# A change to a kernel

A Trainium2 kernel in Tile. Each change is traced through the code before it is run; then its result is given, and at the end why.

## The inputs

From the reference program:

~~~python
D_MODEL = 1024
BATCH = 1
SEQ = 512
DEPTH = 1
MIX_WIDTH = D_MODEL
CONV_WIDTH = MIX_WIDTH // 2
CONV_GROUPS = 8
CONV_K = 3
RET_WIDTH = MIX_WIDTH - CONV_WIDTH
RET_HEADS = 4
RET_HEAD_DIM = RET_WIDTH // RET_HEADS
RET_CHUNK = 128
ROPE_BASE = 10000.0
D_FF = 4 * D_MODEL
NORM_EPS = 1e-6
IN_COLS = 3 * CONV_WIDTH + 4 * RET_WIDTH
HEAD_DIM = 64
N_FOX_HEADS = 8
N_DSA_HEADS = 8
N_IDX_HEADS = 4
IDX_DIM = 64
TOPK_MAX = 256
Q_BLOCK = 128
N_BUCKETS = 32
MAX_DISTANCE = 128
D_FF_2 = 4 * D_MODEL
EPS = 1e-6
FOX_W = N_FOX_HEADS * HEAD_DIM
DSA_W = N_DSA_HEADS * HEAD_DIM
SPLIT_SIZES = [
    FOX_W, FOX_W, FOX_W,
    N_FOX_HEADS,
    DSA_W, DSA_W, DSA_W,
    N_IDX_HEADS * IDX_DIM,
    IDX_DIM,
    N_IDX_HEADS,
    D_MODEL, D_MODEL,
]
D_IN = int(sum(SPLIT_SIZES))
SPLIT_POINTS = [int(v) for v in np.cumsum(SPLIT_SIZES)[:-1]]
_drawn_inputs = setup_inputs
def setup_inputs(seed=0):
    out = dict(first_inputs(seed))
    for name, value in second_inputs(seed + 1).items():
        if name != "x":
            out[name + "_2"] = value
    return out
def setup_inputs(seed=0):
    import zlib
    import numpy as np
    out = dict(_drawn_inputs(seed))
    spreads = {}
    factors = {'ret_norm_g': 2.887,
     'g_norm1_2': 5.156,
     'b_forget_2': 7.234,
     'g_norm2_2': 3.928,
     'g_final_2': 2.906}
    for name, (base, spread) in spreads.items():
        noise = np.random.default_rng([zlib.crc32(name.encode()), seed]).standard_normal(out[name].shape)
        drawn = base * np.exp(spread * noise) if base else spread * noise
        out[name] = __import__('jax').numpy.asarray(drawn.astype(out[name].dtype))
    for name, factor in factors.items():
        out[name] = (out[name] * factor).astype(out[name].dtype)
    return out
~~~

## The kernel

This version passes the check below. Parts that the changes do not touch are left out, as marked.

~~~python
import numpy as np
import concourse.bass as bass
from concourse import mybir
F32 = mybir.dt.float32
F32R = mybir.dt.float32r
AF = mybir.ActivationFunctionType
OP = mybir.AluOpType
AX = mybir.AxisListType
S = 512
D = 1024
NT = S // 128
KT = D // 128
EPS = 1e-6
NEG = -1.0e30
LOWEST = -3.0e38
# ... lines 16 to 21 stand in the diff
for _n, _c in VECS:
    VOFF[_n] = _o
    _o += _c
NV = _o
def weight_groups():
    g = []
    def full(key, w, c0, n, r0=0):
        for j in range(n):
            g.append(((key, j), w, r0, 8, c0 + 256 * j, 256))
    full("rq", "w_in", 1536, 2)
    full("rk", "w_in", 2048, 2)
    full("rv", "w_in", 2560, 2)
    full("rg", "w_in", 3072, 2)
    for half in range(2):
        for key, c0 in (("cc", 512), ("ch", 1024), ("cb", 0)):
            g.append(((key, half), "w_in", 0, 8, c0 + 256 * half, 256))
    full("wo", "w_out", 0, 4)
    for up, down in (((0, 1), 0), ((2,), 1), ((3,), 2), ((), 3)):
        for c in up:
            full("up%d" % c, "w_up", 1024 * c, 4)
        full("dn%d" % down, "w_down", 0, 4, 1024 * down)
    full("qi", "w_in_2", 3080, 1)
    for j in range(2):
        g.append((("qf", j), "w_in_2", 0, 8, 256 * j, 256))
        g.append((("kf", j), "w_in_2", 0, 8, 512 + 256 * j, 256))
        g.append((("vf", j), "w_in_2", 0, 8, 1024 + 256 * j, 256))
    full("qd", "w_in_2", 1544, 2)
    full("kd", "w_in_2", 2056, 2)
    full("vd", "w_in_2", 2568, 2)
    full("gf", "w_in_2", 3404, 4)
    for j in range(2):
        g.append((("bf", j), "w_branch_fox_2", 0, 4, 512 * j, 512))
    full("gd", "w_in_2", 4428, 4)
    for j in range(2):
        g.append((("bd", j), "w_branch_dsa_2", 0, 4, 512 * j, 512))
    full("wo2", "w_out_2", 0, 4)
    for up, down in (((0, 1), 0), ((2,), 1), ((3,), 2), ((), 3)):
        for c in up:
            full("m%d" % c, "w_mlp1_2", 1024 * c, 4)
        for hf in range(2):
            for kk in range(2):
                g.append((("o%d" % down, 2 * hf + kk), "w_mlp2_2", 1024 * down + 512 * kk, 4, 512 * hf, 512))
# ... lines 64 to 66 left out
def laid_out(inp):
    f = {k: np.asarray(v) for k, v in inp.items()}
    out = {}
    x = f["x"].reshape(S, D)
    out["x_t"] = x.T.reshape(KT, 128, S).transpose(1, 0, 2)
    k = shape_constants()
    vecs = np.concatenate([f[n].reshape(-1, 128) for n, _ in VECS], 0).T
    out["consts"] = np.concatenate([vecs] + [k.pop(n) for n in ("k_ident", "k_mask", "k_ind")], 1)
    out.update(k)
    w = np.empty((len(GROUPS), 128, 2048), np.float32)
    for j, (_, name, r0, nk, c0, nc_) in enumerate(GROUPS):
        w[j] = f[name][r0:r0 + 128 * nk, c0:c0 + nc_].reshape(nk, 128, nc_).transpose(1, 0, 2).reshape(128, 2048)
    out["wts"] = w
    sm = np.zeros((8, 128, 128), np.float32)
    wi2 = f["w_in_2"].reshape(8, 128, -1)
    sm[:, :, 0:68] = wi2[:, :, 3336:3404]
    sm[:, :, 96:104] = wi2[:, :, 1536:1544]
    out["wsmall"] = sm.transpose(1, 0, 2)
# ... lines 85 to 88 left out
def shape_constants():
    half = 64
    inv = (1.0 / (10000.0 ** (np.arange(half) / half)).astype(np.float32)).astype(np.float32)
    ang = (np.arange(S, dtype=np.float32)[:, None] * inv[None, :]).astype(np.float32)
# ... lines 93 to 95 left out
    x = np.arange(S)[None, :] - np.arange(128)[:, None]
    dec = []
    for h in range(4):
        g = np.log(1.0 - 2.0 ** (-5.0 - h))
        dec.append(np.where(x >= 0, np.exp(g * np.maximum(x, 0)), 0.0) * 128 ** -0.5)
# ... lines 101 to 113 left out
def dap(ap, off, dims):
    return bass.AP(tensor=ap.tensor, offset=ap.offset + off, ap=dims)
class Kern:
# ... lines 117 to 122 left out
    def S8(self, shape, dt=F32, name="s8t"):
        return self.s8.tile(shape, dt, tag="s8", name=name)
    def act(self, nk, dt, name):
        aps = []
        for t0 in range(0, nk, 4):
            t = self.S8([128, min(4, nk - t0), S], dt, name)
            aps += [t[:, j, :] for j in range(min(4, nk - t0))]
        return aps
    def W5(self, name, dt=F32, n=S):
        return self.wk.tile([128, n], dt, tag="w5", name=name)
    def X4(self, name, n=D):
        return self.wk.tile([128, n], F32, tag="x4", bufs=3, name=name)
    def P(self, tag, name):
        return self.ps.tile([128, S], F32, tag=tag, bufs={"M": 3, "A": 2, "B": 2, "C": 1}[tag], name=name)
    def small(self, n, name):
        return self.sm.tile([128, n], F32, tag="sm", name=name)
# ... lines 139 to 146 left out
    def wdma(self, j):
# ... lines 148 to 150 left out
        if GROUPS[j][0] == ("qi", 0):
            raw = self.S8([128, nk, ncol], F32, "raw")
        else:
            raw = self.wp.tile([128, nk, ncol], F32, tag="raw", bufs=2, name="raw")
        self.nc.sync.dma_start(raw, self.I["wts"][j].rearrange("p (k c) -> p k c", k=nk))
        self.gdma[j] = raw
    def wsplit(self, j, part, parts=2, by_k=False):
# ... lines 158 to 163 left out
        if j not in self.gsplit:
            if GROUPS[j][0] in (("rq", 0), ("qi", 0), ("m0", 0), ("m0", 1)):
                hi, lo = (self.S8([128, nk, ncol], F32R, "wqi") for _ in range(2))
            else:
                hi = self.wp.tile([128, nk, ncol], F32R, tag="whi", bufs=2, name="whi")
                lo = self.wp.tile([128, nk, ncol], F32R, tag="wlo", bufs=2, name="wlo")
            self.gsplit[j] = (hi, lo, set())
        hi, lo, done = self.gsplit[j]
        if (part, parts) in done:
            return
        done.add((part, parts))
        if by_k:
            ks = slice(part * nk // parts, (part + 1) * nk // parts)
            a, b, c = raw[:, ks, :], hi[:, ks, :], lo[:, ks, :]
        else:
            cs = slice(part * ncol // parts, (part + 1) * ncol // parts)
# ... lines 180 to 191 left out
        mm(ps, lh, rh, start=start, stop=False)
        mm(ps, lh, rl, start=False, stop=False)
        mm(ps, ll, rh, start=False, stop=stop)
    def tiles_T(self, cols, xh, xl, ts=slice(0, S), ks=None, part=(True, True), pss=None):
# ... lines 196 to 198 left out
        if pss is None:
            pss = [self.P(self.banks.pop(0) if self.banks else "M" if j < 3 else "C", "mmps")[:, :n]
                   for j in range(len(cols))]
        for k in ks:
            for ps, (hi, lo, m) in zip(pss, cols):
                cs = slice(m * 128, (m + 1) * 128)
# ... lines 205 to 207 left out
    def tile_N(self, ps, hi, lo, i, xh, xl, k0=0, nk=8, start=True, stop=True):
        mm = self.nc.tensor.matmul
        ts = slice(i * 128, (i + 1) * 128)
# ... lines 211 to 260 left out
    def rstd(self, dst, ss, n, width, bias=EPS):
        ms = self.small(width, "ms")
        if isinstance(bias, float):
            self.nc.vector.tensor_scalar(ms, ss, 1.0 / n, bias, op0=OP.mult, op1=OP.add)
        else:
            self.nc.vector.scalar_tensor_tensor(ms, ss, 1.0 / n, bias, op0=OP.mult, op1=OP.add)
        self.nc.gpsimd.tensor_tensor(dst, ms, self.mhalf[:, :width], op=OP.pow)
    def colsum(self, ps1, sq, i):
        self.nc.tensor.matmul(ps1, sq[:, i * 128:(i + 1) * 128], self.ones[:, 0:1], start=True, stop=True)
    def hilo(self, hi, lo, src, scale=None):
        nc = self.nc
        if scale is None:
            nc.scalar.activation(hi, src, AF.Copy)
            nc.vector.tensor_tensor(lo, src, hi.bitcast(F32), op=OP.subtract)
        else:
            nc.scalar.mul(hi, src, scale)
            nc.vector.scalar_tensor_tensor(lo, src, scale, hi.bitcast(F32), op0=OP.mult, op1=OP.subtract)
    def bcast_cols(self, cols, tag, name):
        ps = self.P(tag, name)
        for i in range(cols.shape[1]):
            self.nc.tensor.transpose(ps[:, i * 128:(i + 1) * 128], cols[:, i:i + 1].to_broadcast([128, 128]),
                                     self.ident)
        return ps[:, :128 * cols.shape[1]]
    def norm_apply(self, items):
        nc = self.nc
        last = None
        for hi, lo, src, g, rB, shift in items:
            t = self.W5("na")[:, :src.shape[1]]
            nc.vector.scalar_tensor_tensor(t, src, g, rB, op0=OP.mult, op1=OP.mult)
            nc.scalar.activation(hi, t, AF.Identity, bias=shift)
# ... lines 291 to 295 left out
    def start(self):
# ... lines 297 to 303 left out
        if WARM:
            ps = self.P("A", "wu")
            for _ in range(WARM):
                nc.tensor.matmul(ps[:, :128], self.ones, self.ones, start=True, stop=True)
        C = cp.tile([128, NV + 258], F32, name="C")
        nc.gpsimd.dma_start(C, I["consts"])
        self.V, self.ident = C[:, :NV], C[:, NV:NV + 128]
        self.mask, self.ind = C[:, NV + 128:NV + 256], C[:, NV + 256:NV + 258]
        self.ht = [self.S8([128, 4, S], F32, "hT") for _ in range(2)]
        self.h = [self.ht[k // 4][:, k % 4, :] for k in range(KT)]
        raw, parts = [], []
        for g in range(2):
            raw.append(self.wp.tile([128, 8, 256], F32, tag="raw", bufs=2, name="raw"))
            parts.append(I["wts"][g].rearrange("p (k c) -> p k c", k=8))
            self.gdma[g] = raw[g]
        chunks = ((0, 1), (1, 2), (2, 4), (4, 6), (6, 8))
        for a, b in chunks:
            nc.sync.dma_start(raw[0][:, a:b, :], parts[0][:, a:b, :])
            nc.sync.dma_start(self.ht[a // 4][:, a % 4:a % 4 + b - a, :], I["x_t"][:, a:b, :])
            nc.sync.dma_start(raw[1][:, a:b, :], parts[1][:, a:b, :])
        self.rope = self.S8([128, 2, S], F32, "rope")
        nc.sync.dma_start(self.rope, I["k_rope"].rearrange("p (a s) -> p a s", a=2))
        ssq = self.W5("ssq1")
# ... lines 327 to 329 left out
        def square(k):
            if k == 0:
                nc.scalar.activation(ssq, self.h[k], AF.Square)
            else:
                sq = self.W5("sq1")
                nc.scalar.activation(sq, self.h[k], AF.Square)
                self.later(lambda: nc.vector.tensor_tensor(ssq, sq, ssq, op=OP.add))
        for a, b in chunks:
            for k in range(a, b):
                self.hilo(uh[k], ul[k], self.h[k], self.col("norm1_g", k))
# ... lines 340 to 356 left out
    def stats1(self, ssq):
        nc, cp = self.nc, self.cp
        self.rs, self.rsh = cp.tile([128, 4], F32, name="rs1"), cp.tile([128, 4], F32, name="rsh1")
        ps = self.P("A", "st1")
        for i in range(NT):
# ... lines 362 to 364 left out
    def spread_rstd1(self):
        nc = self.nc
        pb = self.bcast_cols(self.rs, "A", "rB")
        self.rB, self.rBB = self.W5("rB"), self.W5("rBB")
        for a in range(2):
            nc.vector.tensor_tensor(self.rope[:, a, :], pb, self.rope[:, a, :], op=OP.mult)
        nc.scalar.copy(self.rB, pb)
        nc.vector.tensor_tensor(self.rBB, self.rB, self.rB, op=OP.mult)
    def l1_inproj(self, pss0):
# ... lines 374 to 376 left out
        self.rv = self.S8([128, NT, S], F32, "rv")
        self.G = self.S8([128, NT, S], F32, "G")
        self.yh, self.yl = self.act(8, F32R, "yh"), self.act(8, F32R, "yl")
        self.dec = self.S8([128, 4, S], F32, "dec")
        prod, cv = {}, {}
        rg = {}
        def late_loads():
            nc.gpsimd.dma_start(self.dec, self.I["k_dec"].rearrange("p (h s) -> p h s", h=4))
            rg["b"] = self.W5("rgb")
            nc.gpsimd.dma_start(rg["b"], dap(self.I["ret_norm_g"], 0, [[0, 128], [1, S]]))
        def ev_rope(dst):
            def ev(m, ps):
                t1, t2 = self.W5("rp1"), self.W5("rp2")
                nc.scalar.copy(t2[0:64], ps[64:128])
                nc.scalar.copy(t2[64:128], ps[0:64])
                nc.vector.tensor_tensor(t1, ps, cosT, op=OP.mult)
                nc.vector.tensor_tensor(t2, t2, sinT, op=OP.mult)
                nc.vector.tensor_tensor(dst[m], t1, t2, op=OP.add)
# ... lines 395 to 402 left out
        def ev_g(g):
            def ev(b, ps):
                cs = slice(g * 256, (g + 1) * 256)
                for t in range(2):
                    i = 2 * b + t
                    p = ps[:, 256 * t:256 * t + 256]
                    w = self.W5("th", n=256)
                    nc.scalar.activation(w, p, AF.Tanh, scale=self.rsh[:, i:i + 1])
# ... lines 411 to 414 left out
        def ev_cc(j, ps):
            t = self.W5("cp", n=S + 2)
# ... lines 417 to 419 left out
        def ev_ch(j, ps):
            t = prod.pop(j)
            nc.vector.tensor_tensor(t[:, 2:], ps, t[:, 2:], op=OP.mult)
            c = self.W5("cv")
            nc.vector.tensor_scalar(c, t[:, 0:S], self.col("conv_w", j), None, op0=OP.mult)
            nc.vector.scalar_tensor_tensor(c, t[:, 1:S + 1], self.col("conv_w", 4 + j), c, op0=OP.mult, op1=OP.add)
            nc.vector.scalar_tensor_tensor(c, t[:, 2:S + 2], self.col("conv_w", 8 + j), c, op0=OP.mult, op1=OP.add)
# ... lines 427 to 429 left out
        def ev_cb(j, ps):
            y = cv[j]
            nc.vector.tensor_tensor(y, ps, y, op=OP.mult)
            csq[j] = self.W5("csq")
            nc.scalar.activation(csq[j], y, AF.Square)
        def conv_norm(j):
            y = cv.pop(j)
            sq = csq.pop(j)
            pst = self.P("A", "cst")
            for i in range(NT):
# ... lines 440 to 443 left out
            rw = self.W5("crw")
            nc.vector.tensor_copy(rw.rearrange("p (a b) -> p a b", a=8), rs.unsqueeze(2).to_broadcast([128, 8, 64]))
            yield
            pb = self.P("A", "cb")
            for i in range(NT):
                nc.tensor.transpose(pb[:, i * 128:(i + 1) * 128], rw[:, i * 128:(i + 1) * 128], self.ident)
            nc.vector.scalar_tensor_tensor(y, pb, self.col("conv_norm_g", j), y, op0=OP.mult, op1=OP.mult)
            self.hilo(self.yh[j], self.yl[j], y)
            yield
        def ret(h):
            pts = self.S8([128, 1280], F32, "rpt")
            offs, pss, o = [], [], 0
            for j in range(NT):
                w = S - 128 * j
                if j < 3:
                    pf, c = self.P("A" if j < 2 else "B", "rs"), 0
                else:
                    c = 256
                pss.append(pf[:, c:c + w])
                nc.tensor.matmul(pss[j], self.rk[h][:, 128 * j:128 * j + 128], self.rq[h][:, 128 * j:],
                                 start=True, stop=True)
                offs.append(o)
                o += w
            for j in range(NT):
                w = S - 128 * j
                nc.vector.tensor_tensor(pts[:, offs[j]:offs[j] + w], pss[j], self.dec[:, h, :w], op=OP.mult)
            yield
            po = self.P("C", "ro")
            for i in range(NT):
                for j in range(i + 1):
                    c = offs[j] + (i - j) * 128
                    nc.tensor.matmul(po[:, i * 128:(i + 1) * 128], pts[:, c:c + 128],
                                     self.rv[:, j, h * 128:(h + 1) * 128], start=(j == 0), stop=(j == i))
            osb, y = self.W5("ro_sb"), self.W5("ry")
            ss, rs = self.small(4, "rss"), self.small(4, "rrs")
            nc.scalar.activation(osb, po, AF.Square)
            nc.vector.tensor_reduce(ss, osb.rearrange("p (i e) -> p i e", i=NT), axis=AX.X, op=OP.add)
            self.rstd(rs, ss, 128, 4)
            yield
            for i in range(NT):
                cs = slice(i * 128, (i + 1) * 128)
                nc.vector.scalar_tensor_tensor(y[:, cs], po[:, cs], rs[:, i:i + 1],
                                               self.G[:, i, h * 128:(h + 1) * 128], op0=OP.mult, op1=OP.mult)
            yield
            pt = self.P("B", "ryT")
            for i in range(NT):
                nc.tensor.transpose(pt[:, i * 128:(i + 1) * 128], y[:, i * 128:(i + 1) * 128], self.ident)
            self.hilo(self.yh[4 + h], self.yl[4 + h], pt)
# ... lines 492 to 502 left out
        def plan(g, *slots):
            for n in slots:
                side.setdefault(n, []).append(lambda: next(g))
# ... lines 506 to 509 left out
        side.setdefault(5, []).append(late_loads)
        hi, lo = self.group(("rk", 0))
        evq, evk = ev_rope(self.rq), ev_rope(self.rk)
        k0 = self.tiles_T([(hi, lo, 0)], self.uh, self.ul, ks=[0, 1, 2], part=(True, False), pss=[self.P("B", "mmps")])
# ... lines 514 to 517 left out
        k1 = self.tiles_T([(hi, lo, 1)], self.uh, self.ul, pss=[self.P("B", "mmps")])
# ... lines 519 to 528 left out
    def ada_start(self):
        self.cB = self.X4("cB")
        self.nc.gpsimd.dma_start(self.cB, dap(self.I["c_2"], 0, [[0, 128], [1, D]]))
# ... lines 532 to 534 left out
    def ada_load(self, j):
        if j < 48:
            self.adaw[j] = self.X4("adaw")
            self.nc.gpsimd.dma_start(self.adaw[j], self.I["w_ada_t"][j])
    def ada_step(self):
# ... lines 540 to 544 left out
        w = self.adaw.pop(j)
        self.nc.vector.scalar_tensor_tensor(w, w, 1.0, self.cB, op0=OP.mult, op1=OP.mult,
                                            accum_out=self.adac[:, j:j + 1])
# ... lines 548 to 565 left out
    def l1_outproj(self, tails):
        nc = self.nc
        self.u2h, self.u2l = self.act(KT, F32R, "u2h"), self.act(KT, F32R, "u2l")
        self.ssq = self.W5("ssq")
        def ev(m, ps):
            h = self.h[m]
            nc.vector.tensor_tensor(h, ps, h, op=OP.add)
            self.hilo(self.u2h[m], self.u2l[m], h, self.col("norm2_g", m))
            if m == 0:
                nc.scalar.activation(self.ssq, h, AF.Square)
            else:
                sq = self.W5("sq")
# ... lines 578 to 583 left out
        p0 = self.tiles_T(c0, self.yh, self.yl, ks=early[:3], part=(True, False))
# ... lines 585 to 588 left out
        self.tiles_T(c0, self.yh, self.yl, ks=early[3:], part=(False, False), pss=p0)
# ... lines 590 to 592 left out
        self.tiles_T(c1, self.yh, self.yl, ks=early[:2], part=(True, False), pss=p1)
        for g in tails:
            next(g)
        self.tiles_T(c1, self.yh, self.yl, ks=early[2:4], part=(False, False), pss=p1)
        self.tiles_T(c0, self.yh, self.yl, ks=[2, 3], part=(False, True), pss=p0)
# ... lines 598 to 601 left out
        self.tiles_T(c1, self.yh, self.yl, ks=early[4:] + [2, 3], part=(False, True), pss=p1)
        self.pend = lambda: [ev(2 + m, p1[m]) for m in range(2)]
        for g in (2, 3):
            for u in self.units_T(("wo", g), self.yh, self.yl, ev, 2 * g):
                self.unit(u)
        self.dump("yT", self.yh)
    def l1_rstd2(self):
        nc = self.nc
        self.r2B = self.W5("r2B")
        ps = self.P("A", "r2ps")
        nc.tensor.matmul(ps, self.ones, self.ssq, start=True, stop=True)
        t = self.W5("r2t")
        nc.vector.tensor_scalar(t, ps, 1.0 / D, EPS, op0=OP.mult, op1=OP.add)
        nc.vector.reciprocal(self.r2B, t)
    def up_evac(self, hh, hl, by=None):
        nc = self.nc
        def ev(m, ps, ts=slice(0, S)):
            r = self.W5("relu")[:, :ts.stop - ts.start]
# ... lines 620 to 633 left out
    def l1_down(self, c, store, acc):
        nc = self.nc
        hh, hl = store[c]
        def ev(m, ps, ts=slice(0, S)):
            h = self.h[m]
            if c == 0:
                nc.scalar.copy(acc[m], ps)
# ... lines 641 to 649 left out
        if c == 3:
            self.sqs = self.S8([128, 2, S], F32, "sqs")
        ng = 2 if c == 3 else 4
        return [u for g in range(ng) for u in self.units_T(("dn%d" % c, g), hh, hl, ev, 2 * g)]
    def squares(self, m, h):
        nc = self.nc
        t = self.X4("sqn").rearrange("p (w c) -> p w c", w=2) if m else None
        d = t if m else self.sqs
        nc.scalar.activation(d[:, 0], h, AF.Square)
        nc.scalar.activation(d[:, 1], h, AF.Square, scale=self.col("final_norm_g", m))
        if m:
            self.later(lambda: nc.vector.tensor_tensor(self.sqs, t, self.sqs, op=OP.add))
    def l1_mlp(self):
# ... lines 663 to 678 left out
        for n, f in enumerate((lambda: up(0, skip=1), lambda: up(1), lambda: dn(0), lambda: up(2), lambda: dn(1),
                               lambda: up(3, by=self.r2B), lambda: dn(2), lambda: dn(3))):
            for j, u in enumerate(f()):
# ... lines 682 to 688 left out
                if n == 6 and j == 1:
                    self.wdma(GIDX["qi", 0])
                if n == 6 and j in (5, 7):
                    self.wsplit(GIDX["qi", 0], (j - 5) // 2)
                self.unit(u, fill=self.ada_step)
        self.hd3 = store[3]
    def boundary(self):
# ... lines 696 to 699 left out
        TS = [slice(0, 256), slice(256, 512)]
# ... lines 701 to 707 left out
        def ev(m, th):
            ts = TS[th]
            sq = self.W5("sqh").rearrange("p (w c) -> p w c", w=2)
# ... lines 711 to 713 left out
            nc.scalar.activation(sq[:, 1], h, AF.Square, scale=fg[:, m:m + 1])
            self.later(lambda: nc.vector.tensor_tensor(self.sqs[:, :, ts], sq, self.sqs[:, :, ts], op=OP.add))
        def stats(th):
            ps = self.P("A", "bst")
# ... lines 718 to 723 left out
            nc.vector.tensor_scalar(em, ps[:, 0:2], EPS / D, EPS * EPS, op0=OP.mult, op1=OP.add)
            self.rstd(r1[th], ps[:, 2:4], D, 2, bias=em)
            self.rstd(rf[th], ps[:, 0:2], D, 2)
        def spread(th):
            pb[th] = self.bcast_cols(r1[th], "B", "r1B")
        def apply(th, ks):
            ts = TS[th]
            self.norm_apply([(uh[k][:, ts], ul[k][:, ts], self.h[k][:, ts], self.cg1[:, k:k + 1], pb[th],
                              self.ada[:, k:k + 1]) for k in ks])
        def split(key):
            for p in range(2):
                self.wsplit(GIDX[key], p)
        self.group(("dn3", 2))
        for m in (4, 5):
            mm(m, 0)
        self.flush()
        split(("dn3", 3))
        ev(4, 0)
        ev(5, 0)
        self.wdma(GIDX["qf", 0])
        for m in (6, 7):
            mm(m, 0)
            ev(m, 0)
        self.later()
        mm(4, 1)
        stats(0)
        ev(4, 1)
        mm(5, 1)
        spread(0)
        ev(5, 1)
        apply(0, range(0, 4))
        mm(6, 1)
        ev(6, 1)
        apply(0, range(4, 5))
        mm(7, 1)
        ev(7, 1)
        self.later()
# ... lines 761 to 768 stand in the diff
                nc.scalar.copy(self.qi[:, m, TS[th]], pss[1 + m])
        p0 = self.tiles_T(cols, uh, ul, TS[0], ks=[0, 1, 2, 3], part=(True, False))
        stats(1)
        apply(0, range(7, 8))
        self.tiles_T(cols, uh, ul, TS[0], ks=[4, 5, 6], part=(False, False), pss=p0)
        spread(1)
        self.tiles_T(cols, uh, ul, TS[0], ks=[7], part=(False, True), pss=p0)
        apply(1, range(KT))
        first_evac(0, p0)
        p1 = self.tiles_T(cols, uh, ul, TS[1], pss=[self.P(t, "mmps")[:, :256] for t in "CAB"])
        split(("qf", 0))
        def rest():
            first_evac(1, p1)
            nc.vector.tensor_copy(self.kk[0:64], self.sf[0:64])
            nc.vector.tensor_copy(self.kk[64:128], self.sf[0:64])
        self.pend = rest
        self.rfs = rf
        self.dump("h2", self.h)
    def final_norm1(self):
        nc = self.nc
        pf = self.P("B", "rfBp")
        for th in range(2):
            for i in range(2):
                nc.tensor.transpose(pf[:, (2 * th + i) * 128:(2 * th + i + 1) * 128],
                                    self.rfs[th][:, i:i + 1].to_broadcast([128, 128]), self.ident)
        for k in range(KT):
            nc.vector.scalar_tensor_tensor(self.h[k], self.h[k], self.col("final_norm_g", k), pf,
                                           op0=OP.mult, op1=OP.mult)
            nc.gpsimd.dma_start(self.x1d[k], self.h[k])
            if k % 2:
                yield
        self.dump("x1", self.h)
    def l2_small_load(self):
        nc = self.nc
        t = self.S8([128, 2, 8, 128], F32R, "shi")
        self.shi, self.slo = t[:, 0], t[:, 1]
        r = self.X4("sraw").rearrange("p (k c) -> p k c", k=8)
# ... lines 806 to 808 left out
    def l2_forget(self):
        nc, I = self.nc, self.I
        sf = self.sf
        bf = self.bf
        R = slice(96, 104)
        z, a, m = self.W5("fz"), self.W5("fa"), self.W5("fm")
        nc.vector.tensor_scalar(z[R], sf[R], bf[R], None, op0=OP.add)
        nc.vector.tensor_scalar(m[R], z[R], 0.0, None, op0=OP.min)
        nc.scalar.activation(a[R], z[R], AF.Abs)
        nc.scalar.activation(a[R], a[R], AF.Exp, scale=-1.0)
        nc.scalar.activation(a[R], a[R], AF.Ln, bias=1.0)
        nc.vector.tensor_tensor(m[R], m[R], a[R], op=OP.subtract)
        fF = self.W5("fF")
        nc.gpsimd.memset(fF, 0.0)
        nc.vector.memset(z[R], 1.0)
        nc.vector.tensor_tensor_scan(fF[R], z[R], m[R], 0.0, op0=OP.mult, op1=OP.add)
        nc.vector.tensor_scalar(a[R], fF[R], -1.0, None, op0=OP.mult)
        nc.gpsimd.dma_start(self.fd, a[R])
        yield
        pw = self.P("A", "wiT")
        for i in range(NT):
            nc.tensor.transpose(pw[:, i * 128:(i + 1) * 128], sf[:, i * 128:(i + 1) * 128], self.ident)
        self.wi = self.l2.tile([128, NT, 4], F32, tag="wi", name="wi")
        nc.vector.tensor_scalar(self.wi, pw.rearrange("p (i c) -> p i c", i=NT)[:, :, 64:68], 0.5, None, op0=OP.mult)
        yield
        pF = self.P("A", "FT")
        for i in range(NT):
            nc.tensor.transpose(pF[:, i * 128:(i + 1) * 128], fF[:, i * 128:(i + 1) * 128], self.ident)
        self.Ft = self.l2.tile([128, NT, 8], F32, tag="Ft", name="Ft")
        nc.vector.tensor_copy(self.Ft, pF.rearrange("p (i c) -> p i c", i=NT)[:, :, 96:104])
        yield
    def bias_load(self):
# ... lines 841 to 843 left out
        self.oh = self.X4("oh", n=640)
        nc.gpsimd.dma_start(self.oh[0:32], I["k_onehot"])
        self.bf = self.l2.tile([128, 1], F32, tag="bf", name="bf")
        nc.gpsimd.dma_start(self.bf[96:104], dap(I["b_forget_2"], 0, [[1, 8], [1, 1]]))
    def bias_table(self):
        nc = self.nc
        t = self.X4("rbt", n=640)
        for c0, n in ((0, 512), (512, 128)):
            p = self.P("A", "rbp")
            nc.tensor.matmul(p[0:8, :n], self.rb, self.oh[0:32, c0:c0 + n], start=True, stop=True)
            nc.vector.tensor_copy(t[0:8, c0:c0 + n], p[0:8, :n])
        nc.gpsimd.dma_start(self.bd, t[0:8])
    def l2_select(self):
        nc = self.nc
        self.sel = self.S8([128, 3, S], F32, "sel")
        for i in (3, 2, 1):
            W = 128 * (i + 1)
            isc = self.W5("isc")
            for hd in range(4):
                R = slice(64 * (hd % 2), 64 * (hd % 2) + 64)
                ps = self.P("A", "ips")
                nc.tensor.matmul(ps[:, :W], self.qi[R, hd // 2, i * 128:(i + 1) * 128], self.kk[R, :W],
                                 start=True, stop=True)
                r = self.W5("ir")
                nc.scalar.activation(r[:, :W], ps[:, :W], AF.Relu, scale=0.125)
                if hd == 0:
                    nc.vector.tensor_scalar(isc[:, :W], r[:, :W], self.wi[:, i, 0:1], None, op0=OP.mult)
                else:
                    nc.vector.scalar_tensor_tensor(isc[:, :W], r[:, :W], self.wi[:, i, hd:hd + 1], isc[:, :W],
                                                   op0=OP.mult, op1=OP.add)
                yield
            nc.vector.tensor_tensor(isc[:, W - 128:W], isc[:, W - 128:W], self.mask, op=OP.add)
            wkt = self.W5("topk")
            src = isc
            for r in range(16):
                m8 = self.sm.tile([128, 8], F32, tag="m8", bufs=2, name="m8")
                nc.vector.max(m8, src[:, :W])
                nc.vector.match_replace(wkt[:, :W], m8, src[:, :W], LOWEST)
                src = wkt
                yield
            s = self.sel[:, i - 1, :W]
            nc.vector.tensor_tensor(s, isc[:, :W], wkt[:, :W], op=OP.is_gt)
            nc.vector.tensor_scalar(s, s, -NEG, NEG, op0=OP.mult, op1=OP.add)
            yield
    def heads(self, kind, order):
        nc = self.nc
        units = []
        q, k = self.act(4, F32, "q" + kind), self.act(4, F32, "k" + kind)
        v = self.S8([128, NT, S], F32, "v" + kind)
        self.qkv[kind] = (q, k, v)
        def evq(m, ps):
            nc.scalar.mul(q[m], ps, 0.125)
        def evk(m, ps):
            nc.scalar.copy(k[m], ps)
        def evv(g):
            return lambda b, ps: nc.scalar.copy(v[:, 2 * b:2 * b + 2, g * 256:(g + 1) * 256],
                                                ps.rearrange("p (t c) -> p t c", t=2))
        for o in order:
            g = int(o[1])
            if o[0] == "v":
                units += self.units_N(("v" + kind, g), self.uh, self.ul, evv(g))
            else:
                units += self.units_T((o[0] + kind, g), self.uh, self.ul, evq if o[0] == "q" else evk, 2 * g)
        return units
    def gate_units(self, kind):
        g = self.gates[kind] = self.act(KT, F32, "g" + kind)
        ev = lambda m, ps: self.nc.scalar.activation(g[m], ps, AF.Tanh, scale=0.5)
        return [u for j in range(4) for u in self.units_T(("g" + kind, j), self.uh, self.ul, ev, 2 * j)]
    def yacts(self, kind):
        self.y[kind] = (self.act(4, F32R, "y%sh" % kind), self.act(4, F32R, "y%sl" % kind))
    def l2_mix(self):
        nc = self.nc
        units = self.heads("f", ["q0", "k0", "v0", "q1", "k1", "v1"])
        units += self.heads("d", ["q0", "q1", "k0", "k1", "v0", "v1"])
        units += self.gate_units("f")
        self.yacts("f")
        def ev_bf(m, ps):
            g = self.gates["f"][m]
            nc.vector.scalar_tensor_tensor(g, g, 1.0, ps, op0=OP.add, op1=OP.mult)
        for j in range(2):
            units += self.units_T(("bf", j), *self.y["f"], ev_bf, 4 * j)
        units += self.gate_units("d")
        self.yacts("d")
        at = Attention(self)
        fn, fg, sel = self.final_norm1(), self.l2_forget(), self.l2_select()
        step = lambda g, n: sum(1 for _ in zip(range(n), g))
        n0, credit, selecting = 6, 0.0, True
# ... lines 931 to 937 stand in the diff
            def front(n=n, tick=tick):
                if n in (1, 4):
                    step(fg, 1)
                if tick:
                    at.front()
            def fill(n=n, tick=tick):
                nonlocal selecting
                if n == 0:
                    step(fg, 1)
                if n == n0 - 3:
                    at.bias(0)
                if n < 4:
# ... lines 950 to 956 stand in the diff
        self.flush()
        while not at.done():
            at.front()
            at.chain_a()
            at.chain_b()
    def l2_merge(self):
        nc = self.nc
        self.mh, self.ml = self.act(KT, F32R, "mh"), self.act(KT, F32R, "ml")
        self.x2 = self.act(KT, F32, "x2")
        def ev(m, ps):
            t = self.W5("br")
            nc.vector.scalar_tensor_tensor(t, self.gates["d"][m], 1.0, ps, op0=OP.add, op1=OP.mult)
            nc.vector.tensor_tensor(t, t, self.gates["f"][m], op=OP.add)
            self.hilo(self.mh[m], self.ml[m], t)
        k = 0
        self.banks = list("AABBMMMCAA")
        for j in range(2):
            for u in self.units_T(("bd", j), *self.y["d"], ev, 4 * j):
                self.unit(u)
                nc.gpsimd.dma_start(self.x2[k], self.x1d[k])
                k += 1
    def l2_wout(self):
        nc = self.nc
        self.sqc = self.W5("sqc")
        TS = [slice(0, 256), slice(256, 512)]
        pss, r, pb = {}, {}, {}
        def ev(m, ps):
            x = self.x2[m]
            nc.vector.scalar_tensor_tensor(x, ps, self.gh[:, m:m + 1], x, op0=OP.mult, op1=OP.add)
            if m == 0:
                nc.scalar.activation(self.sqc, x, AF.Square)
            else:
                s = self.W5("sq2")
                nc.scalar.activation(s, x, AF.Square)
                self.later(lambda: nc.vector.tensor_tensor(self.sqc, s, self.sqc, op=OP.add))
        def evh(m, th):
            ts = TS[th]
            x = self.x2[m][:, ts]
            q = self.W5("sqh")[:, :256]
# ... lines 996 to 1003 left out
        def stats(th):
            ps = self.P("A", "nst")
# ... lines 1006 to 1009 left out
        def spread(th):
            pb[th] = self.bcast_cols(r[th], "B", "r2Bp")
# ... lines 1012 to 1084 left out
    def x2_natural(self):
        nc = self.nc
        self.x2n = [self.S8([128, 2, D], F32, "x2n") for _ in range(2)]
        for i in range(NT):
            for hf in range(2):
                ps = self.P("AB"[hf], "x2T")
                for j in range(4):
                    nc.tensor.transpose(ps[:, j * 128:(j + 1) * 128], self.x2[4 * hf + j][:, i * 128:(i + 1) * 128],
                                        self.ident)
                nc.scalar.copy(self.x2n[i // 2][:, i % 2, hf * 512:(hf + 1) * 512], ps)
            yield
        self.gB = self.S8([128, 2, D], F32, "gB")
        nc.gpsimd.dma_start(self.gB[:, 1, :], dap(self.I["g_final_2"], 0, [[0, 128], [1, D]]))
        for hf in range(2):
            nc.scalar.copy(self.gB[:, 0, hf * 512:(hf + 1) * 512],
                           self.bcast_cols(self.ada[:, 40 + 4 * hf:44 + 4 * hf], "AB"[hf], "g2p"))
        yield
    def l2_down(self, c, store):
# ... lines 1103 to 1108 left out
        for hf in range(2):
            cs = slice(hf * 512, (hf + 1) * 512)
            pss = {}
            def make(kk, i, hf=hf, cs=cs, pss=pss):
                key = ("o%d" % c, 2 * hf + kk)
                halves = last and hf == 1 and i == NT - 1
                def residual(ps, cs, acc):
                    n = cs.stop - cs.start
                    t = self.W5("dt")[:, :n]
# ... lines 1118 to 1120 left out
                    if last:
                        nc.scalar.activation(t, x, AF.Square, accum_out=self.ssf[:, acc:acc + 1])
                def ev():
                    if kk == 0 or halves:
# ... lines 1125 to 1130 left out
                def mm():
                    hi, lo = self.group(key)
                    if kk == 0:
                        pss[i] = [self.P(t, "dn")[:, :256] for t in "MC"] if halves else self.P("AB"[i // 2], "dn")
                    if not halves:
                        self.tile_N(pss[i], hi, lo, i, hh, hl, 4 * kk, 4, start=(kk == 0), stop=(kk == 1))
                        return ev
                    for b in range(2):
                        bs = slice(256 * b, 256 * b + 256)
                        self.tile_N(pss[i][b], hi[:, :, bs], lo[:, :, bs], i, hh, hl, 4 * kk, 4, start=(kk == 0),
                                    stop=(kk == 1))
                        if kk == 1:
# ... lines 1143 to 1146 left out
                            residual(pss[i][b], slice(cs.start + 256 * b, cs.start + 256 * b + 256), 3 * i + 1 + b)
# ... lines 1148 to 1150 left out
            units += [make(kk, i) for kk in range(2) for i in range(NT)]
        return units
    def scaled(self, i, part):
# ... lines 1154 to 1158 left out
        final = i == NT - 1
# ... lines 1160 to 1164 left out
            nc.vector.scalar_tensor_tensor(base, ss[:, 1:2], 1.0 / D, base, op0=OP.mult, op1=OP.add)
            nc.vector.tensor_tensor(x[:, 512:768], x[:, 512:768], g[:, 512:768], op=OP.mult)
            return
        ms, r = self.small(1, "ms"), self.small(1, "fr")
        nc.vector.scalar_tensor_tensor(ms, ss[:, part:part + 1], 1.0 / D, base, op0=OP.mult, op1=OP.add)
        nc.gpsimd.tensor_tensor(r, ms, self.mhalf[:, 0:1], op=OP.pow)
        of = self.out.rearrange("b s d -> (b s) d")[i * 128:(i + 1) * 128, :]
        if final:
            nc.vector.tensor_tensor(x[:, 768:], x[:, 768:], g[:, 768:], op=OP.mult)
            nc.vector.tensor_scalar(x[:, 512:], x[:, 512:], r, None, op0=OP.mult)
            nc.sync.dma_start(of[:, 512:], x[:, 512:])
            nc.scalar.mul(x[:, :512], x[:, :512], r)
            nc.scalar.dma_start(of[:, :512], x[:, :512])
            return
        (nc.vector if i == NT - 2 else nc.gpsimd).tensor_tensor(x[:, 512:], x[:, 512:], g[:, 512:], op=OP.mult)
        def end():
            nc.vector.tensor_scalar(x[:, 512:], x[:, 512:], r, None, op0=OP.mult)
            nc.scalar.mul(x[:, :512], x[:, :512], r)
            nc.sync.dma_start(of, x)
        self.later(end)
    def l2_mlp(self, store):
        up = lambda c, **k: self.mlp_up("m%d", c, self.uh, self.ul, store, **k)
        dn = lambda c: self.l2_down(c, store)
        xn = self.x2_natural()
        for n, f in enumerate((lambda: up(0, skip=2), lambda: up(1), lambda: dn(0), lambda: up(2), lambda: dn(1),
                               lambda: up(3), lambda: dn(2), lambda: dn(3))):
            for j, u in enumerate(f()):
                if n == 0 and j < 4:
                    next(xn)
                if n == 1 and j == 0:
                    next(xn)
                self.unit(u)
        self.flush()
    def build(self, upto=99):
        tc = self.tc
        from contextlib import ExitStack
        with ExitStack() as st:
            P = lambda name, bufs, **kw: st.enter_context(tc.tile_pool(name=name, bufs=bufs, **kw))
# ... lines 1203 to 1209 stand in the diff
            self.x1d = [dr.tile([128, S], F32, name="x1d%d" % k) for k in range(KT)]
            self.fd = dr.tile([8, S], F32, name="fd")
            self.bd = dr.tile([8, 640], F32, name="bd")
            self.ps = P("ps", 1, space=bass.MemoryType.PSUM)
            st.enter_context(tc.manual_schedule())
            p0 = self.start()
            tails = self.l1_inproj(p0)
            if upto < 1:
                return
            self.l1_outproj(tails)
            self.l1_mlp()
            self.boundary()
            if upto < 3:
                return
            self.l2_mix()
            self.l2_merge()
            store = self.l2_wout()
            if upto < 4:
                return
            self.l2_mlp(store)
# ... lines 1230 to 1264 stand in the diff
            else:
                m = K.mask if i == 0 else K.sel[:, i - 1, :W]
                nc.vector.tensor_tensor(d, bh[:, W - 1::-1], m, op=OP.add)
    def front(self):
        nc, K, n = self.nc, self.K, self.n
# ... lines 1270 to 1285 stand in the diff
            po = K.P("C", "po")
            for j in range(NT):
                for par in range(2):
                    h = 2 * a + par
                    nc.tensor.matmul(po[64 * par:64 * par + 64, j * 128:], v[:, j, h * 64:(h + 1) * 64],
                                     self.PT[kind, h][:, j, j * 128:], start=(j == 0), stop=(j == NT - 1),
                                     skip_group_check=True)
            yh, yl = K.y[kind]
# ... lines 1294 to 1342 stand in the diff
        "final_norm_g", "c_2", "w_ada_2", "b_ada_2", "g_norm1_2", "w_in_2", "b_forget_2", "rel_bias_2",
        "w_branch_fox_2", "w_branch_dsa_2", "w_out_2", "g_norm2_2", "w_mlp1_2", "w_mlp2_2", "g_final_2"]
def kernel(**inputs):
    import concourse.bacc as bacc
    import concourse.tile as tile
    from concourse.bass_utils import run_bass_kernel_spmd
    nc = bacc.Bacc("TRN2", target_bir_lowering=False, num_devices=1)
    arrays = laid_out({n: inputs[n] for n in _INS})
    I = {n: nc.dram_tensor(n, a.shape, mybir.dt.from_np(a.dtype), kind="ExternalInput").ap()
         for n, a in arrays.items()}
    out = nc.dram_tensor("out_0", N_OUT, F32, kind="ExternalOutput").ap()
    with tile.TileContext(nc) as tc:
        Kern(nc, tc, I, out).build()
    r = run_bass_kernel_spmd(nc, [arrays], core_ids=[0])
    return r.results[0]["out_0"]
~~~

## The check

Each version is built for the chip and then run in the instruction-level simulator with its race detector on. The run must end, and the outputs must be finite and agree with the reference within bounds. A version can fail by a data race, a semaphore race, a deadlock, NaN or inf, wrong values, a read of memory that it has not written, or a refusal by the build. The simulator fills memory that was never written with NaN and refuses most reads of bytes that still belong to an earlier tile. Tile gives a tile its slot at its first write; tiles of one tag take their slots in the order in which the code first writes them, while other ready work may be reordered; a deadlock over slots is found when the kernel is built.

## Change 1, to the kernel above

~~~diff
--- before.py
+++ after.py
@@ -16,6 +16,7 @@
 N_OUT = (1, S, D)
 LAG = 3
 WARM = 10
+RATE = (0.52, 0.8)
 VECS = [("norm1_g", 8), ("conv_w", 12), ("conv_norm_g", 4), ("norm2_g", 8), ("final_norm_g", 8),
         ("g_norm1_2", 8), ("g_norm2_2", 8), ("b_ada_2", 48)]
 VOFF, _o = {}, 0
@@ -761,8 +762,9 @@
         apply(0, range(5, 7))
         qg = self.gsplit[GIDX["qi", 0]]
         cols = [(self.shi, self.slo, 0), (qg[0], qg[1], 0), (qg[0], qg[1], 1)]
-        self.qi = self.S8([128, 2, S], F32, "qi")
-        self.kk, self.sf = self.W5("kk"), self.W5("sf")
+        qi = self.S8([128, 3, S], F32, "qi")
+        self.qi, self.kk = qi[:, 0:2], qi[:, 2]
+        self.sf = self.W5("sf")
         def first_evac(th, pss):
             nc.scalar.copy(self.sf[:, TS[th]], pss[0])
             for m in range(2):
@@ -931,7 +933,7 @@
         for n, u in enumerate(units):
             tick = False
             if n >= n0:
-                credit += (0.5 if u[2] else 1.0) * (0.7 if selecting else 1.0)
+                credit += (0.5 if u[2] else 1.0) * (RATE[0] if selecting else RATE[1])
                 if credit >= 0.99:
                     credit -= 1.0
                     tick = True
@@ -950,7 +952,7 @@
                     step(fn, 1)
                 if n >= 1 and selecting:
                     selecting = step(sel, 2 if n < 4 or tick else 3) > 0
-                if selecting and at.n == 15:
+                if selecting and at.n == 11:
                     step(sel, 1000)
                     selecting = False
             self.unit(u, front, fill=fill, chain=at if tick else None)
@@ -1203,7 +1205,7 @@
             self.cp = P("const", 1)
             self.s8 = P("s8", 16)
             self.wp = P("wts", 1)
-            self.wk = P("work", 7)
+            self.wk = P("work", 8)
             self.sm = P("small", 8)
             self.l2 = P("l2", 1)
             dr = P("dram", 1, space=bass.MemoryType.DRAM)
@@ -1230,35 +1232,39 @@
 class Attention:
     def __init__(self, K):
         self.K, self.nc = K, K.nc
-        self.ticks = [(kind, h, ii) for kind in "fd" for h in range(8) for ii in ((3, 0), (2, 1))]
+        self.ticks = [(kind, a, ii) for kind in "fd" for a in range(4) for ii in ((3,), (2,), (1, 0))]
         self.n = 0
         self.lg, self.bh, self.PT, self.qk = {}, {}, {}, {}
         self.pv_at, self.yev = {}, None
     def done(self):
         return self.n > len(self.ticks) + 1
     def bias(self, t):
-        if t >= len(self.ticks) or t % 2:
+        if t >= len(self.ticks) or t % 3:
             return
-        kind, h, _ = self.ticks[t]
-        bh = self.K.W5("bh")
-        if kind == "f":
-            self.nc.sync.dma_start(bh, dap(self.K.fd, h * S, [[0, 128], [1, S]]))
-        else:
-            self.nc.sync.dma_start(bh, dap(self.K.bd, h * 640, [[1, 128], [1, S]]))
-        self.bh[t // 2] = bh
+        kind, a, _ = self.ticks[t]
+        for h in (2 * a, 2 * a + 1):
+            bh = self.bh[kind, h] = self.K.W5("bh")
+            if kind == "f":
+                self.nc.sync.dma_start(bh, dap(self.K.fd, h * S, [[0, 128], [1, S]]))
+            else:
+                self.nc.sync.dma_start(bh, dap(self.K.bd, h * 640, [[1, 128], [1, S]]))
+    def parts(self, t):
+        _, a, ii = self.ticks[t]
+        r = []
+        for par in range(2):
+            o = 0
+            for i in ii:
+                r.append((2 * a + par, i, S * par + o, o, 128 * (i + 1)))
+                o += 128 * (i + 1)
+        return r
     def prep(self, t):
         if t >= len(self.ticks):
             return
         nc, K = self.nc, self.K
-        kind, h, ii = self.ticks[t]
-        bh = self.bh[t // 2]
-        lg = K.X4("lg", n=640)
-        self.lg[t] = lg
-        o = 0
-        for i in ii:
-            W = 128 * (i + 1)
-            d = lg[:, o:o + W]
-            o += W
+        kind = self.ticks[t][0]
+        lg = self.lg[t] = K.X4("lg")
+        for h, i, o, _, W in self.parts(t):
+            d, bh = lg[:, o:o + W], self.bh[kind, h]
             if kind == "f":
                 nc.scalar.activation(d, bh[:, :W], AF.Identity, bias=K.Ft[:, i, h:h + 1])
                 nc.gpsimd.tensor_tensor(d[:, W - 128:], d[:, W - 128:], K.mask, op=OP.add)
@@ -1270,16 +1276,17 @@
         if n == 0:
             self.prep(0)
         if n < len(self.ticks):
-            kind, h, ii = self.ticks[n]
+            kind, a, ii = self.ticks[n]
             q, k, _ = K.qkv[kind]
-            R = slice(64 * (h % 2), 64 * (h % 2) + 64)
-            self.qk[n] = []
+            self.qk[n] = [K.P("A", "qk") for _ in range(2)]
+            o = 0
             for i in ii:
                 W = 128 * (i + 1)
-                ps = K.P("A", "qk")
-                nc.tensor.matmul(ps[:, :W], q[h // 2][R, i * 128:(i + 1) * 128], k[h // 2][R, :W],
-                                 start=True, stop=True)
-                self.qk[n].append(ps)
+                for par in range(2):
+                    R = slice(64 * par, 64 * par + 64)
+                    nc.tensor.matmul(self.qk[n][par][:, o:o + W], q[a][R, i * 128:(i + 1) * 128], k[a][R, :W],
+                                     start=True, stop=True)
+                o += W
         if n - 2 in self.pv_at:
             kind, a = self.pv_at.pop(n - 2)
             v = K.qkv[kind][2]
@@ -1294,49 +1301,46 @@
             self.yev = lambda: K.hilo(yh[a], yl[a], po)
         self.tev = []
         if 0 <= n - 1 < len(self.ticks):
-            kind, h, ii = self.ticks[n - 1]
+            kind, a, ii = self.ticks[n - 1]
             lg = self.lg.pop(n - 1)
-            if (kind, h) not in self.PT:
-                self.PT[kind, h] = K.S8([128, NT, S], F32, "PT")
-            o = 0
-            for i in ii:
-                pt = K.P("B", "ptT")
+            if ii[0] == 3:
+                for h in (2 * a, 2 * a + 1):
+                    self.PT[kind, h] = K.S8([128, NT, S], F32, "PT")
+            pts = [K.P("B", "ptT") for _ in range(2)]
+            for h, i, o, b, W in self.parts(n - 1):
+                pt = pts[h % 2]
                 for j in range(i + 1):
-                    nc.tensor.transpose(pt[:, j * 128:(j + 1) * 128], lg[:, o + j * 128:o + (j + 1) * 128], K.ident)
-                o += 128 * (i + 1)
+                    nc.tensor.transpose(pt[:, b + j * 128:b + (j + 1) * 128], lg[:, o + j * 128:o + (j + 1) * 128],
+                                        K.ident)
                 self.tev.append((self.PT[kind, h][:, 0:i + 1, i * 128:(i + 1) * 128],
-                                 pt[:, :128 * (i + 1)].rearrange("p (j c) -> p j c", c=128)))
-            if h % 2 and ii[0] == 2:
-                self.pv_at[n - 1] = (kind, h // 2)
+                                 pt[:, b:b + W].rearrange("p (j c) -> p j c", c=128)))
+            if ii[0] == 1:
+                self.pv_at[n - 1] = (kind, a)
     def chain_a(self):
         nc, K, n = self.nc, self.K, self.n
-        self.bias(n + 2)
-        parts = []
+        self.now = []
         if n < len(self.ticks):
-            lg = self.lg[n]
-            o = 0
-            for i, ps in zip(self.ticks[n][2], self.qk.pop(n)):
-                W = 128 * (i + 1)
-                st = K.sm.tile([128, 4], F32, tag="st", bufs=6, name="st")
-                parts.append((lg[:, o:o + W], ps[:, :W], st))
-                o += W
-        for d, ps, st in parts:
+            lg, qk = self.lg[n], self.qk.pop(n)
+            for h, i, o, b, W in self.parts(n):
+                st = K.sm.tile([128, 4], F32, tag="st", bufs=8, name="st")
+                self.now.append((lg[:, o:o + W], qk[h % 2][:, b:b + W], st))
+        for d, ps, st in self.now:
             nc.vector.tensor_tensor_reduce(out=d, in0=ps, in1=d, op0=OP.add, op1=OP.max, scale=1.0, scalar=LOWEST,
                                            accum_out=st[:, 0:1])
             nc.vector.tensor_scalar(st[:, 1:2], st[:, 0:1], -1.0, None, op0=OP.mult)
-        for d, ps, st in parts:
+        for d, ps, st in self.now:
             nc.scalar.activation(d, d, AF.Exp, bias=st[:, 1:2], accum_out=st[:, 2:3])
-        self.parts = parts
     def chain_b(self):
-        nc, K, n, parts = self.nc, self.K, self.n, self.parts
+        nc, K, n = self.nc, self.K, self.n
         for j, (dst, src) in enumerate(self.tev):
-            (nc.scalar.copy if j == 0 else nc.vector.tensor_copy)(dst, src)
+            (nc.scalar.copy if j % 2 == 0 else nc.vector.tensor_copy)(dst, src)
         if self.yev:
             self.yev()
             self.yev = None
-        for d, ps, st in parts:
+        for d, ps, st in self.now:
             nc.vector.reciprocal(st[:, 3:4], st[:, 2:3])
             nc.vector.tensor_scalar(d, d, st[:, 3:4], None, op0=OP.mult)
+        self.bias(n + 2)
         self.prep(n + 1)
         self.n += 1
 _INS = ["x", "norm1_g", "w_in", "conv_w", "conv_norm_g", "ret_norm_g", "w_out", "norm2_g", "w_up", "w_down",
~~~

### Trace

1. Hunks, in order.
 - `RATE = (0.52, 0.8)` is a new constant.
 - `qi` becomes `[128, 3, S]` in tag `s8`. `kk` is plane 2 of it and leaves tag `w5`.
 - The credit rate changes from 0.7/1.0 to `RATE`.
 - The selection cutoff moves from `at.n == 15` to 11.
 - Pool `work` goes from 7 to 8 bufs.
 - `ticks` becomes 24 entries over head pairs, with `ii` of `(3,)`, `(2,)`, `(1, 0)`.
 - `bias` loads two `bh` tiles. `parts(t)` is new. `lg` is `[128, 1024]`.
 - `front` puts par 0 and par 1 in two `A` banks, and the transposes in two `B` banks.
 - `chain_a`/`chain_b` use `self.now`, `st` has 8 bufs, and `bias` moves to `chain_b`.

2. `qi`/`kk`. The tile is 6 KiB. Slots of tag `s8` are already 8 KiB, from `[128, 4, S]`, so there is no growth. Planes 0 and 1 are written by `first_evac`, plane 2 by the two copies in `rest` over both partition halves. `self.kk[R, :W]` is two-dimensional, and `qi[R]` and `kk[R]` start on the same partition.

3. Space. `s8` 16 x 8192 = 131072; `raw`, `whi`, `lo` 6 x 8192 = 49152; `x4` 3 x 4096 = 12288, already sized by `n=D`; `w5` 8 x 2056, padded to 2080, = 16640. The sum is 209152 of about 212992 (224 less 16 KiB), leaving 3840. Against that: `C` is (104 + 258) x 4 = 1448, padded to 1472; `ones`, at 128 columns, is 512; `sm` about 256; `m8` 64; `st` 8 x 32 = 256; `wi`, `Ft`, `bf` 224. That makes 2784, and 1056 remain for `ada`, `adac` (192 each if 48 columns), `rs1`, `rsh1`, `mhalf`, `cg1` and similar. Some of those allocations are left out, so the total cannot be fully formed; the known part fits.

4. Index arithmetic. For `(3,)`: par 0 gives o=0, b=0, W=512; par 1 gives o=512. For `(1, 0)`: par 0 gives i=1 at 0:256 and i=0 at 256:384; par 1 the same from 512 in `lg`, with `b` again 0 and 256. In `front`, `o` advances by W after both parities, so the `qk` columns equal `b`. The `pt` columns use the same `b`, ending at 384 of 512. `PT` receives columns of i=3, 2, 1, 0 for key blocks up to i, which covers every `[:, j, j*128:]` that PV reads.

5. Do the two row tiles collide? Par 0 uses partitions 0-63 and par 1 uses 64-127, back to back. The Trainium skill's PSUM page says different row tiles may not access one bank at once. `self.qk[n] = [K.P("A", "qk") for _ in range(2)]` gives each parity its own tile, and a PSUM tile is padded to a bank, so the two row tiles of one tick's `qk` write different banks. In the `(1, 0)` tick the second `start=True` clears bits, not data, and the first group is already finished.

6. Two engines on one `B` bank: in the `(1, 0)` tick, `tev` entries 0 and 1 both read `pts[0]`, one by `nc.scalar.copy` and one by `nc.vector.tensor_copy`. Unordered, this is a collision even for two reads. Both accesses are to the same tile, and Tile's bank-level dependency tracking serializes same-bank pairs of two engines, so they are ordered.

7. PSUM slots. A tick still takes two `A` and two `B` tiles, exactly the bufs, as the two-element `ii` did earlier. `pf` of `final_norm1` holds a `B` only for n = 0..3, before the first tick.

8. Tick timing, assuming two units per 256-column group: f heads 0-11, d heads 12-23, `gf` 24-31, `bf` 32-39 (half size), `gd` 40-47. Credit at 0.52: tick 0 at n=7, tick 1 at 9, and so on to tick 9 at 25 (0.40 left). n=26 gives 0.92, no tick. n=27 gives 1.44, tick 10, 0.44 left.
 Selection has 3 x 21 = 63 yields: 6 by n=3, 15 by 6, 17 at 7, 62 at 25, 63 at 26, and a zero step at 27 ends it. Then at 0.8: tick 11 at 28, tick 12 at 29, none at 30 (0.84), tick 13 at 31.

9. Is `y["f"]` complete before `bf` reads it? Pair 3 has ticks 9-11; `pv_at[11]` is set in front 12 and popped in front 13; `yev` runs in `chain_b` of 13, at unit 31. The first `bf` unit is 32. It holds by one unit. The body of `unit` is left out, but `chain=at` is passed to unit 31's own call. The old count gives 26 x 0.7 = 18.2, needing 18 ticks by the same unit, which supports the assumed unit counts.

10. Is `sel` ready? `prep(12)` runs in `chain_b` of tick 11 at n=28; the last selection instructions come at n=26 or 27, and the cutoff at `at.n == 11` also precedes it. d tick 12 at n=29 needs units 12-23, already emitted.

11. `s8` live count against 16. `qi` is last read at yield 46, n=19. At n=20: `uh`/`ul` 4, `sel` 1, f 3, d 3, `PT` 2, `y` 2 = 15. At n=24 `gf` makes 16. At n=28 the second `gf` tile arrives while front 11, in the same unit, makes the last use of f `q` and `k`; the earlier version's tick 15 also fell at 28, so the pressure is equal. At n=37: 4+1+3+2+2+2+2 = 16; at 44, with `gd` in place of `yf`, 16. `PT` never exceeds two: PV of pair p and the new `PT` tiles share front 3p+4, PV first.

12. `w5` live count. `bias(n + 2)` for the next pair comes before the last `prep` of the current pair, so four `bh` are live, plus `isc` and one of `ir`/`topk`: six of eight. At n=3: two `bh`, `fF`, `isc` and one more, five. No slot waits on a later instruction. `bias(3p)` is in `chain_b` of 3p-2 and its first `prep` in that of 3p-1, so each load precedes its reader; `bias(0)` at n=3 follows the `fd` store at n=0.

13. `lg` needs at most two live `x4` tiles plus the one whose transposes are already issued. `st` holds at most four per tick of eight. `self.parts` is now a method and nothing printed overwrites it; `self.now` is empty past tick 23. `done` trips at 26, after the PV of pair 23 in front 25.

14. Weighing: no printed line gives a fault. The riskiest new access is `bf` reading `y["f"]`, closed by tick 13 landing on unit 31. Next is the SBUF total with its unseen remainder, and the `s8` margin of zero. The forecast is that the version passes.

Verdict before the run: it passes the check (chance of passing: 75 in 100).

### Result

The version read memory that it had not written, or went out of bounds.

~~~text
RuntimeError: Attempt to read data for sbuf tensor ydh_4591 (id: 448) accessed memory that's potentially conflicting with
  - PT_6547 (line 125, 
~~~

## Trying a fix

The message refuses a read of `ydh_4591`, `y["d"]`'s high half, on bytes still owned by `PT_6547`; its text is cut there. `self.yev = lambda: K.hilo(yh[a], yl[a], po)` looks `a` up when `chain_b` calls it. Change 1's `kind, a, ii = self.ticks[n - 1]`, formerly with `h`, rebinds `a` later in the same `front`. Pair p is popped at n = 3p+4, when `ticks[3p+3]` names the next pair. For "d", pairs 0, 1, 2 go to indices 1, 2, 3; at n = 25 nothing rebinds, so pair 3 also goes to 3 and index 0 is never written. For "f" the four results are rotated. The repair is to fix `a` when the lambda is made, which keeps both unpackings. `po`, `yh` and `yl` are not rebound; no other printed lambda of `Attention` has the slip.

~~~diff
--- before.py
+++ after.py
@@ -1299,5 +1299,5 @@
                                      skip_group_check=True)
             yh, yl = K.y[kind]
-            self.yev = lambda: K.hilo(yh[a], yl[a], po)
+            self.yev = lambda a=a: K.hilo(yh[a], yl[a], po)
         self.tev = []
         if 0 <= n - 1 < len(self.ticks):
~~~

The default argument holds the popped pair, so all four indices of both `y` are written, each with its own pair. Tile counts, space and issue order stay the same. The failing run read all of `y["f"]` without refusal, although its index 0 was written only at tick 13, which supports the timing before `bf`. Wrong values in the new `parts` or `PT` layout could still be hidden, but the recounted columns agree, so a pass is likely. Chance of passing: 88 in 100.

The patched version passed the check.

The pass confirms that binding `a` when the lambda is made cures the fault; the patched version was not run on a chip. It adds no order and gives up no overlap and no part of change 1. Renaming `a` in `kind, a, ii = self.ticks[n - 1]` and in the uses below it would also serve. `RATE`, the eight `work` bufs and the moved `bias` were run only together, so none is proven alone.

## Why change 1 failed

The rule is Python's: a closure sees a variable's latest value at the call, while a default argument is evaluated at creation. It is visible in the code. The earlier kernel unpacked `kind, h, ii` below the lambda, so nothing rebound `a` before `chain_b` ran. A chip would be harmed: stale bytes and permuted heads would enter the result (not run on a chip).

The trace in hindsight. Step 9 went wrong. It asked when `y["f"]` is complete and checked the unit at which the write is issued, not the plane that it writes, taking `a` to mean still the popped pair. `y["d"]` got no such check at all.

The printed diff shows the rename from `kind, h, ii` to `kind, a, ii` a few lines below the lambda, in the same function. Evaluating `self.ticks[n - 1]` at n = 13 gives ("d", 0, (3,)), which already contradicts a write to plane 3.

Step 13 checked the reused name `self.parts` for overwriting but not the reused local `a`. It also says "the PV of pair 23", which should be tick 23, pair 3 of d. Step 14's "no printed line gives a fault" falls with step 9.

The tick and selection counts in step 8 recount correctly. Step 9's "26 x 0.7 = 18.2" does not: by step 8's method the old selection ended by n = 28, after which the old rate was 1.0, so 19 ticks fell by unit 31, one more than needed.

To carry over. When a function stores a lambda for later and a change makes any line rebind a name that the lambda captures, by a rename or otherwise, evaluate each captured name at the time of the call, first and last trips included. Then check that the planes written cover every plane read.
